# A change to a kernel

A Trainium2 kernel in raw Bass. Each change is traced through the code before it is run; then its result is given, and at the end why.

## The inputs

From the reference program:

~~~python
D_MODEL = 1024
BATCH = 1
SEQ = 1024
DEPTH = 2
GRID_W = 64
CTX_LEN = 256
MLA_HEADS = 8
MLA_NOPE = 64
MLA_ROPE = 32
MLA_V = 64
MLA_QK = MLA_NOPE + MLA_ROPE
MLA_WIDTH = MLA_HEADS * MLA_V
Q_RANK = 256
KV_RANK = 128
SC_WIDTH = 256
SC_K = 3
CF_WIDTH = 256
CF_K = 31
D_MIX = MLA_WIDTH + SC_WIDTH + CF_WIDTH
IN_SPLITS = (Q_RANK, KV_RANK, MLA_ROPE, MLA_WIDTH, SC_WIDTH, SC_WIDTH, SC_WIDTH, SC_WIDTH, 2 * CF_WIDTH, CF_WIDTH)
D_IN = Q_RANK + KV_RANK + MLA_ROPE + MLA_WIDTH + 4 * SC_WIDTH + 3 * CF_WIDTH
ROPE_THETA = 10000.0
Q_BLOCK = 128
EPS = 1e-6
LN_EPS = 1e-5
DEPTH_2 = 1
N_MOD = 6
ADA_SCALE = 0.5
DN_ALPHA = (2 * DEPTH_2) ** 0.25
DN_BETA = (8 * DEPTH_2) ** -0.25
SSD_HEADS = 8
SSD_HEAD_DIM = 64
SSD_INNER = SSD_HEADS * SSD_HEAD_DIM
SSD_GROUPS = 2
SSD_STATE = 128
SSD_CONV = 3
SSD_CHUNK = 128
SSD_XBC = SSD_INNER + 2 * SSD_GROUPS * SSD_STATE
RWKV_HEADS = 4
RWKV_HEAD_DIM = 64
RWKV_WIDTH = RWKV_HEADS * RWKV_HEAD_DIM
RWKV_DECAY_LORA = 64
GLA_HEADS = 4
def setup_inputs(seed=0):
    out = dict(first_inputs(seed))
    for name, value in second_inputs(seed + 1).items():
        if name != "x":
            out[name + "_2"] = value
    return out
def setup_inputs(seed=0):
    import zlib
    import numpy as np
    out = dict(_drawn_inputs(seed))
    spreads = {}
    factors = {'ctx': 3.96,
     'q_norm_w': 8.0,
     'kv_norm_w': 6.849,
     'q_head_norm_w': 8.0,
     'k_head_norm_w': 8.0,
     'cf_conv_b': 5.34,
     'cf_ln_w': 6.617,
     'cf_ln_b': 7.927,
     'cf_pw_b': 4.92,
     'ctx_2': 5.488,
     'c_ctx_2': 6.443,
     'ssd_conv_b_2': 23.3,
     'ssd_dt_bias_2': 81.76,
     'ssd_a_log_2': 2.678,
     'ssd_d_2': 38.528,
     'ssd_norm_w_2': 13.641,
     'rwkv_w2_2': 8.0,
     'rwkv_a0_2': 8.0,
     'rwkv_a2_2': 4.832,
     'rwkv_kk_2': 25.874,
     'rwkv_ka_2': 4.675,
     'rwkv_rk_2': 4.234,
     'rwkv_lnx_w_2': 36.89,
     'rwkv_lnx_b_2': 200.0,
     'gla_gu_2': 5.805,
     'gla_gb_2': 4.408,
     'gla_norm_w_2': 29.616,
     'ln2_b_2': 2.804}
    for name, (base, spread) in spreads.items():
        noise = np.random.default_rng([zlib.crc32(name.encode()), seed]).standard_normal(out[name].shape)
        drawn = base * np.exp(spread * noise) if base else spread * noise
        out[name] = jnp.asarray(drawn.astype(out[name].dtype))
    for name, factor in factors.items():
        out[name] = (out[name] * factor).astype(out[name].dtype)
    return out
~~~

## The kernel

This version passes the check below. Parts that the changes do not touch are left out, as marked.

~~~python
from contextlib import ExitStack, nullcontext
import numpy as np
import concourse.bass as bass
from concourse import mybir
F32 = mybir.dt.float32
U32 = mybir.dt.uint32
I32 = mybir.dt.int32
ALU = mybir.AluOpType
ACT = mybir.ActivationFunctionType
AX = mybir.AxisListType
P = 128
NCTX = 256
NX = 1024
T = NCTX + NX
NT = T // P
D = 1024
KT = D // P
HN = 8
QK = 96
DIN = 2720
NIN = 3504
PW = 1328
CO = 16
XO = 288
TB3 = [(0, 256), (256, 512), (768, 512)]
GRIDW = 64
RCH = 64
# ... lines 28 to 34 stand in the diff
def host_constants():
    parts, at, n = [], {}, 0
    def put(name, a):
        nonlocal n
        a = np.asarray(a, np.float32)
        full = np.zeros((P, a.shape[1]), np.float32)
        full[:a.shape[0]] = a
        parts.append(full)
        at[name] = (n, a.shape[1])
        n += a.shape[1]
    i = np.arange(P)
    r, c = i[:, None], i[None, :]
    put("id", r == c)
    put("ones", np.ones((P, P)))
    put("le", r <= c)
    put("ge", r >= c)
    put("lt", r < c)
    put("gt", r > c)
    half = lambda m: np.concatenate([m[:64, :64], m[:64, :64]], 0)
    put("id64", half(r == c))
    levels = {}
    for s in (1, 2, 4, 8, 16, 32):
        same = (r // (2 * s)) == (c // (2 * s))
        levels["lvu", s] = half(same & ((r // s) % 2 == 0) & ((c // s) % 2 == 1))
        levels["lvl", s] = half(same & ((r // s) % 2 == 1) & ((c // s) % 2 == 0))
        if s > 1:
            put(f"lvu{s}", levels["lvu", s])
            put(f"lvl{s}", levels["lvl", s])
    put("lv1", np.concatenate([levels["lvu", 1], levels["lvl", 1], levels["lvu", 1]], 1))
    put("rm", np.concatenate([half(r < c), half(r > c), half(r < c)], 1))
    put("rpf", np.concatenate([half(r < c), half(r <= c), half(r <= c)], 1))
    put("rpb", np.concatenate([half(r > c), half(r >= c), half(r >= c)], 1))
    for name, C, scale in (("r", RCH, -np.exp(-0.5)), ("g", GCH, 1.0)):
        b = (r // C) == (c // C)
        if name == "g":
            put(name + "le", b & (r <= c))
            put(name + "ge", b & (r >= c))
        lo, hi = r % C < C // 2, r % C >= C // 2
        put(name + "cf", scale * ((b & (r <= c)) * 1.0 - (b & lo)))
        put(name + "cb", scale * ((b & (r >= c)) * 1.0 - (b & hi)))
        nch = P // C
        cc = np.arange(nch)[None, :]
        inb = (r // C) == cc
        for key, first, last in (("sf", lo, hi), ("sb", hi, lo)):
            a, z = (inb & first) * 1.0, (inb & last) * 1.0
            if name == "r":
                u, w = (0, 1) if key == "sf" else (1, 0)
                put("r" + key, scale * np.stack([z[:, w], a[:, u], z[:, u] + a[:, w]], 1))
            else:
                back = slice(None, None, -1 if key == "sb" else 1)
                put("g" + key, scale * np.concatenate([z[:, back], a[:, back]], 1))
    put("iota", np.broadcast_to(c[:, :64], (P, 64)))
    put("thr", np.broadcast_to(128.0 * c[:, :8], (P, 8)))
    room = np.array([CAPS[rank] for rank in TURN])
    put("turn", np.stack([TURN, np.cumsum(room) - room, room], 1))
    put("ip", r)
    put("four", r % 32 == c[:, :32])
    tpos = np.arange(NX)
    inv = 10000.0 ** (-np.arange(8, dtype=np.float32) / 8)
    ang = np.concatenate([(tpos // GRIDW)[:, None] * inv, (tpos % GRIDW)[:, None] * inv], 1).astype(np.float32)
    put("cos", np.cos(ang).reshape(8, P, 16).transpose(1, 0, 2).reshape(P, 128))
    put("sin", np.sin(ang).reshape(8, P, 16).transpose(1, 0, 2).reshape(P, 128))
    return np.concatenate(parts, 1), at
COLUMNS = [("c", "c", None), ("cc", "c_ctx", None)]
COLUMNS += [(f"{n}{l}", a, l) for l in range(2) for n, a in (
    ("bmod", "b_mod"), ("nw", "norm_w"), ("cfb", "cf_conv_b"), ("clw", "cf_ln_w"), ("clb", "cf_ln_b"), ("pwb", "cf_pw_b"),
    ("qn", "q_norm_w"), ("kn", "kv_norm_w"), ("scw", "sc_conv_w"), ("cfw", "cf_conv_w"))]
COLUMNS += [("c2", "c_2", None), ("cc2", "c_ctx_2", None), ("adab", "ada_b_2", 0), ("xcw", "ssd_conv_w_2", 0),
            ("xcb", "ssd_conv_b_2", 0), ("mu", "rwkv_mu_2", 0)]
COLUMNS += [(n, n + "_2", 0) for n in ("ln1_w", "ln1_b", "ln2_w", "ln2_b", "ssd_norm_w", "gla_norm_w")]
def host_columns(shapes):
    at, n = {}, 0
    for name, a, l in COLUMNS:
        at[name] = n
        n += int(np.prod(shapes[a] if l is None else shapes[a][1:])) // P
    return at, n
def lay_columns(inputs):
    return np.concatenate([np.asarray(inputs[a] if l is None else inputs[a][l], np.float32).reshape(-1, P).T for _, a, l in COLUMNS], 1)
def lay_tokens(a):
    return a.T.reshape(KT, P, -1).transpose(1, 0, 2)
def lay_experts(w1, w3, w2):
    up = np.concatenate([w1, w3], 2).reshape(-1, KT, P, 512).transpose(0, 2, 1, 3).reshape(-1, P, 4096)
    down = np.asarray(w2).reshape(-1, 2, P, D).transpose(0, 2, 1, 3).reshape(-1, P, 2048)
    return np.concatenate([up, down], 2)
# ... lines 119 to 137 left out
    def at(self, *name):
        c = self.count
        return c.sem, (1 if c.dry else c.known[self.scope + name])
# ... lines 141 to 154 left out
    def at(self, *name):
        i, v = (0, 16) if self.dry else self.known[name]
        return self.sems[i], v
# ... lines 158 to 200 left out
        ps = ctx.enter_context(nc.psum_tensor("banks", [P, 8 * 512], F32))
# ... lines 202 to 215 left out
def program(nc, A, B, out, ar, ps, sems, known, pe, dve, act, pool, sp):
# ... lines 217 to 221 left out
    points = lambda *s: (TC.of(*s), VC.of(*s), SC.of(*s), GC.of(*s))
# ... lines 223 to 236 left out
    def bank(b, n=512, p=P):
# ... lines 238 to 352 left out
        def __init__(self, sq, rs, mean, banks, opened=None, per_lane=0):
# ... lines 354 to 367 left out
        def __init__(self, S, src, dst, centre, eps, acol, scol, block, room, there, columns=lambda e: None, quick=False):
# ... lines 369 to 505 left out
        def __init__(self, S, plan, src, norms, after, fine=None):
# ... lines 507 to 1022 left out
        def __init__(self, S, wdram, blocks, m, ready, opened=None):
# ... lines 1024 to 1178 left out
        S = f"att{l}"
        Tn, Vn, Sn, Gn = points(S)
# ... lines 1181 to 1203 left out
        def before(n, q, step=1):
# ... lines 1205 to 1404 left out
        before = al.o
# ... lines 1406 to 1423 left out
        ssd_w, gla_w, S = al(512), al(256), al(48)
# ... lines 1425 to 1967 left out
    def rwkv():
# ... lines 1969 to 2022 left out
        class lane:
            def __init__(self, i):
# ... lines 2025 to 2036 left out
                self.WT, self.X1, self.UB, self.q1 = (al(256) for _ in range(4))
# ... lines 2038 to 2146 left out
        def pre_vector(e, n):
# ... lines 2148 to 2153 left out
            if n >= 3 and wanted(*items[n - 3]):
                e.wait_ge(*Gn.at("q1", n - 3))
# ... lines 2156 to 2177 left out
            if want:
                e.wait_ge(*Gn.at("q1", n))
                e.tensor_reduce(BS[:, 40 * d + 4 * ti:40 * d + 4 * ti + 4], h4(b.q1), AX.X, ALU.add).then_inc(Vn.hit("bonus", n), 1)
# ... lines 2181 to 2249 left out
        def pre_gpsimd(e, n):
# ... lines 2251 to 2261 left out
            if want:
                if n >= 3 and wanted(*items[n - 3]):
                    e.wait_ge(*Vn.at("bonus", n - 3))
                e.tensor_tensor(b.q1, R[:, ti, :], b.kd, ALU.mult).then_inc(Gn.hit(), 1)
                e.wait_ge(*Gn.own())
                e.tensor_tensor(b.q1, b.q1, rb[6], ALU.mult).then_inc(Gn.hit("q1", n), 1)
# ... lines 2268 to 2508 left out
    def moe_sparse(m2):
        H2, X2 = H[:, :, NCTX:T], X[:, :, NCTX:T]
        NS, NE, SLOTS = sum(CAPS) // 4, 50, 6
# ... lines 2512 to 2543 left out
        both = ps[:, 512:1536]
# ... lines 2545 to 2564 left out
        hT = [al(256) for _ in range(2)]
# ... lines 2566 to 2568 left out
        class blocks:
            def __init__(self, S, q0, turns, word, counts, ld, st, ahead=0, held=False):
                self.S, self.q0, self.q1, self.ld, self.st = S, q0, q0 + sum(turns) // 4, ld, st
# ... lines 2572 to 2576 left out
                for q in range(q0, self.q1):
# ... lines 2578 to 2585 left out
            def sync(self, e):
# ... lines 2587 to 2590 left out
                for i in range(self.ahead, self.n):
                    if i >= SLOTS:
                        e.wait_ge(*Tn.at("down", self.last[i - SLOTS]))
# ... lines 2594 to 2605 left out
            def gpsimd(self, e):
                S, q0, q1, st = self.S, self.q0, self.q1, self.st
# ... lines 2608 to 2623 left out
                for q in range(q0, q1):
                    if q + 3 < q1:
# ... lines 2626 to 2628 left out
                if not self.held:
                    scatter(q1 - 1)
            def tensor(self, e):
                S, q0, q1, ld, st = self.S, self.q0, self.q1, self.ld, self.st
# ... lines 2633 to 2652 left out
                def turn_h(q):
                    e.wait_ge(*Vn.at("hid", q))
                    if q > q0:
                        e.wait_ge(*Sn.at("hT", q - 1))
# ... lines 2657 to 2659 left out
                def down(q):
                    e.wait_ge(*Sn.at("hT", q))
                    if q > q0:
                        e.wait_ge(*Vn.at("out", q - 1))
                    for n in range(2):
                        for f in range(2):
                            for i, rows in self.parts[q]:
                                o = 4096 + 1024 * f + 512 * n
                                op = e.matmul(OBK[rows, 512 * n:512 * n + 512], hT[(q - q0) % 2][:, P * f:P * f + P][:, rows], slot(i)[:, o:o + 512], start=f == 0, stop=f == 1)
                    op.then_inc(Tn.hit("down", q), 1)
                turn_x(q0)
                for q in range(q0, q1):
# ... lines 2672 to 2674 left out
                    if q + 1 < q1:
                        turn_x(q + 1)
                    if q > q0:
                        down(q - 1)
                turn_h(q1 - 1)
                down(q1 - 1)
            def vector(self, e):
                S, q0, q1, st = self.S, self.q0, self.q1, self.st
# ... lines 2683 to 2688 left out
                def down(q):
                    e.wait_ge(*Tn.at("down", q))
# ... lines 2691 to 2695 left out
                for q in range(q0, q1):
# ... lines 2697 to 2700 left out
                    if q + 1 < q1:
                        turn_x(q + 1)
                    if q > q0:
                        down(q - 1)
                    if self.held and q == q1 - 1:
                        picked(e, q)
                down(q1 - 1)
            def scalar(self, e):
                S, q0, q1 = self.S, self.q0, self.q1
# ... lines 2710 to 2715 left out
                def turn_h(q):
                    e.wait_ge(*Tn.at("th", q))
                    if q >= q0 + 2:
                        e.wait_ge(*Tn.at("down", q - 2))
                    e.activation(hT[(q - q0) % 2], HBK[:, 0:256], ACT.Copy).then_inc(Sn.hit("hT", q), 1)
                turn_x(q0)
                for q in range(q0, q1):
# ... lines 2723 to 2728 left out
                    if q + 1 < q1:
                        turn_x(q + 1)
                turn_h(q1 - 1)
# ... lines 2732 to 2738 left out
        most = blocks("blocks", 0, [CAPS[rank] for rank in TURN], 0, (TC, VC, SC, GC), ld, st, ahead=1, held=True)
        final, held = NS - 1, og[(NS - 1) % 3]
        assert [most.rows[q] for q in range(final - 2, NS)] == [[(most.n - 3 + k, slice(0, P))] for k in range(3)]
        kept, open_ = r_d[(most.n - 1) % 2], r_d[most.n % 2]
# ... lines 2743 to 2751 left out
        def kept_sync(e, ld, scope):
            row_bcast_to(e, ld, w2r, A["ln2_w_2"][0], scope, "w")
            row_bcast_to(e, ld, b2r, A["ln2_b_2"][0], scope, "b")
            for i in range(8):
                ld.turn(e)
                e.dma_start(r1[i], kept[P * i:P * i + P, :]).then_inc(ld.hit(scope, "kept", i), 16)
# ... lines 2758 to 3011 left out
        def shared_tensor(e):
# ... lines 3013 to 3022 left out
            for q in range(9):
# ... lines 3024 to 3034 left out
                if q:
                    p = q - 1
                    e.wait_ge(*Vn.at("hid", p))
                    if p:
                        e.wait_ge(*Sn.at("hT", p - 1))
                    else:
                        e.wait_ge(*SC.of("route").at("score", 1))
                    for f in range(2):
                        op = e.transpose(HBK[:, P * f:P * f + P], shd[p % 2][:, P * f:P * f + P], ident)
                    op.then_inc(Tn.hit("turn", p), 1)
                    turn_rows("X", p)
                    e.wait_ge(*Sn.at("hT", p))
                    if p:
                        e.wait_ge(*Vn.at("out", p - 1))
                    for n in range(2):
                        for f in range(2):
                            op = e.matmul(OBK[:, 512 * n:512 * n + 512], shT[p % 2][:, P * f:P * f + P], shw2[:, f, 512 * n:512 * n + 512], start=f == 0, stop=f == 1)
                    op.then_inc(Tn.hit("down", p), 1)
                    yield
        def shared_scalar(e):
            Tn, Vn, Sn, Gn = points("shared")
            def rows_out(kind, ti):
                n = turn_at[kind, ti]
                e.wait_ge(*Tn.at("turned", n))
                if ti >= 2 and kind == "H":
                    e.wait_ge(*ld.at("route", "h", ti - 2))
                elif ti >= 2:
                    e.wait_ge(*Vn.at("sum", ti - 2))
                e.activation((stg if kind == "H" else xst)[ti % 2], both, ACT.Copy, scale=1.0 if kind == "H" else ALPHA).then_inc(Sn.hit("turned", n), 1)
            for q in range(9):
                if q < 8:
                    rows_out("H", q)
                    if q == 0:
                        yield
                    e.wait_ge(*Tn.at("up", q))
                    if q >= 2:
                        e.wait_ge(*Vn.at("hid", q - 2))
                    e.activation(ssg[q % 2], ABK2[q % 2][:, 0:256], ACT.Silu).then_inc(Sn.hit("silu", q), 1)
                if q:
                    p = q - 1
                    e.wait_ge(*Tn.at("turn", p))
                    if p >= 2:
                        e.wait_ge(*Tn.at("down", p - 2))
                    e.activation(shT[p % 2], HBK[:, 0:256], ACT.Copy).then_inc(Sn.hit("hT", p), 1)
                    rows_out("X", p)
                yield
        def shared_vector(e):
            Tn, Vn, Sn, Gn = points("shared")
            for q in range(9):
                if q < 8:
                    e.wait_ge(*Sn.at("silu", q))
                    if q >= 2:
                        e.wait_ge(*Tn.at("turn", q - 2))
                    e.tensor_tensor(shd[q % 2], ssg[q % 2], ABK2[q % 2][:, 256:512], ALU.mult).then_inc(Vn.hit("hid", q), 1)
                if q:
                    p = q - 1
                    e.wait_ge(*Tn.at("down", p))
                    if p >= 2:
                        e.wait_ge(*ld.at("shared", "r", p - 2))
                    e.wait_ge(*Vn.own())
                    e.tensor_tensor(sog[p % 2], OBK, g2r, ALU.mult).then_inc(Vn.hit("out", p), 1)
                    e.wait_ge(*Sn.at("turned", turn_at["X", p]))
                    e.wait_ge(*Vn.own())
                    e.tensor_tensor(sog[p % 2], sog[p % 2], xst[p % 2], ALU.add).then_inc(Vn.hit("sum", p), 1)
                yield
        shared_products = shared_tensor(pe)
        third_out(early_sync, early_tensor, early_vector, early_gpsimd, scores, shared_products)
        route_sync(sp), route_tensor(pe), route_vector(dve), route_scalar(act), route_gpsimd(pool)
        gate()
        rest_counts = [count(f"rest_{n}_done") for n in ("tensor", "vector", "scalar", "gpsimd")]
        rld, rst = landing("rest_loaded"), landing("rest_stored")
        rest = blocks("rest", NS, [4] * NE, 1, rest_counts, rld, rst)
        more = lambda e: e.If(e.value_load(nt[0:1, :].bitcast(I32), min_val=0, max_val=NE) > 0)
        def all_before(e):
            Tn, Vn, Sn, Gn = most.points()
            e.wait_ge(*Tn.at("down", final))
            e.wait_ge(*Vn.at("out", final))
            e.wait_ge(*Sn.at("hT", final))
            for q in range(final):
                for n in range(len(most.rows[q])):
                    e.wait_ge(*st.at("blocks", "r", q, n))
            for name in [("w",), ("b",)] + [("kept", i) for i in range(8)]:
                e.wait_ge(*ld.at("end", *name))
        def rest_tensor(e):
            with more(e):
                all_before(e)
                rest.tensor(e)
        def rest_vector(e):
            with more(e):
                all_before(e)
                rest.vector(e)
                Tn, Vn, Sn, Gn = rest.points()
                e.wait_ge(*rst.at("rest", "held"))
                for q in rest.rows:
                    for n in range(len(rest.rows[q])):
                        e.wait_ge(*rst.at("rest", "r", q, n))
                e.wait_ge(*Tn.at("down", rest.q1 - 1))
                e.memset(held, 0.0).then_inc(Vn.hit(), 1)
                e.memset(pick, 0.0).then_inc(Vn.hit("empty"), 1)
        def rest_scalar(e):
            with more(e):
                all_before(e)
                rest.scalar(e)
        def rest_gpsimd(e):
            with more(e):
                all_before(e)
                rst.turn(e)
                e.indirect_dma_start(kept, bass.IndirectOffsetOnAxis(ap=LB[:, final, 0:1].bitcast(U32), axis=0), held, None, compute_op=ALU.add).then_inc(rst.hit("rest", "held"), 16)
                e.wait_ge(*rst.at("rest", "held"))
                rest.gpsimd(e)
        def rest_sync(e):
            with more(e):
                all_before(e)
                rest.sync(e)
                for c in rest_counts[0:3]:
                    e.wait_ge(c.sem, 1 if dry else c.n)
                for s, v in rst.landed():
                    e.wait_ge(s, v)
                kept_sync(e, rld, "rest")
                for s, v in rld.landed():
                    e.wait_ge(s, v)
        summed = (3, 6)
        pair = lambda i: ps[:, 1024 * ((i + 1) % 4):1024 * ((i + 1) % 4) + 1024]
        base = [pair(i) if i in summed else rr[i] for i in range(8)]
        def end_sync(e):
            Tn, Vn, Sn, Gn = points("end")
            for n in range(len(most.rows[final - 1])):
                e.wait_ge(*st.at("blocks", "r", final - 1, n))
            for i in range(8):
                ld.turn(e)
                e.dma_start(rr[i], open_[P * i:P * i + P, :]).then_inc(ld.hit("end", "open", i), 16)
            for i in range(8):
                e.wait_ge(*Vn.at("done", i))
                ld.turn(e)
                e.dma_start(out[0][P * i:P * i + P, :], r1[i]).then_inc(ld.hit("end", "out", i), 16)
        def end_tensor(e):
            Tn, Vn, Sn, Gn = points("end")
            e.wait_ge(*VC.of("blocks").at("picked", final))
            e.wait_ge(*VC.of("blocks").at("out", final))
            for i in range(8):
                e.wait_ge(*ld.at("end", "kept", i))
                if i >= 4:
                    e.wait_ge(*Vn.at("done" if i - 4 in summed else "both", i - 4))
                halves = [slice(512 * n, 512 * n + 512) for n in range(2)]
                for c in halves:
                    e.matmul(pair(i)[:, c], ident, r1[i][:, c], start=True, stop=False)
                    op = e.matmul(pair(i)[:, c], pick[:, P * i:P * i + P], held[:, c], start=False, stop=i not in summed)
                if i in summed:
                    e.wait_ge(*ld.at("end", "open", i))
                    for c in halves:
                        op = e.matmul(pair(i)[:, c], ident, rr[i][:, c], start=False, stop=True)
                op.then_inc(Tn.hit("both", i), 1)
        def end_vector(e):
            Tn, Vn, Sn, Gn = points("end")
            e.memset(eps, 1e-5).then_inc(Vn.hit("eps"), 1)
            def added(i):
                e.wait_ge(*Tn.at("both", i))
                e.wait_ge(*ld.at("end", "open", i))
                e.tensor_tensor(rr[i], pair(i), rr[i], ALU.add).then_inc(Vn.hit("both", i), 1)
            def last(i):
                if i == 0:
                    e.wait_ge(*ld.at("end", "w"))
                    e.wait_ge(*ld.at("end", "b"))
                e.wait_ge(*Sn.at("root", i))
                e.reciprocal(sd[:, i:i + 1], sd[:, i:i + 1]).then_inc(Vn.hit(), 1)
                e.scalar_tensor_tensor(r1[i], base[i], less[:, i:i + 1], w2r, ALU.add, ALU.mult).then_inc(Vn.hit(), 1)
                e.wait_ge(*Vn.own())
                e.scalar_tensor_tensor(r1[i], r1[i], sd[:, i:i + 1], b2r, ALU.mult, ALU.add).then_inc(Vn.hit("done", i), 1)
            added(0), added(1)
            for i in range(8):
                last(i)
                if i + 2 < 8 and i + 2 not in summed:
                    added(i + 2)
        def end_scalar(e):
            Tn, Vn, Sn, Gn = points("end")
            for i in range(8):
                e.wait_ge(*(Tn if i in summed else Vn).at("both", i))
                if i == 0:
                    e.wait_ge(*Vn.at("eps"))
                e.activation(junk[0], base[i], ACT.Identity, accum_out=less[:, i:i + 1]).then_inc(Sn.hit(), 1)
                e.wait_ge(*Sn.own())
                e.activation(less[:, i:i + 1], less[:, i:i + 1], ACT.Identity, scale=-1.0 / D).then_inc(Sn.hit(), 1)
                e.wait_ge(*Sn.own())
                e.activation(junk[1], base[i], ACT.Square, bias=less[:, i:i + 1], accum_out=sd[:, i:i + 1]).then_inc(Sn.hit(), 1)
                e.wait_ge(*Sn.own())
                e.activation(sd[:, i:i + 1], sd[:, i:i + 1], ACT.Sqrt, scale=1.0 / D, bias=eps).then_inc(Sn.hit("root", i), 1)
# ... lines 3221 to 3274 left out
        for g, at, of in ((0, 0, 8), (2, 8, 32)):
# ... lines 3276 to 3439 left out
    def second_to_third(ended):
# ... lines 3441 to 3466 left out
        def gpsimd(e):
# ... lines 3468 to 3472 left out
            for k in range(KT):
                e.wait_ge(*Vn.at("kept", k))
# ... lines 3475 to 3477 left out
        def convolve(e):
            Tn, Vn, Sn, Gn = points("in2")
            cw, lo, hi = cols["xcw"], CO, XO + NX
            for k in range(KT):
                e.tensor_scalar(X[:, k, NCTX:T], X[:, k, NCTX:T], ALPHA, None, ALU.mult).then_inc(Vn.hit("kept", k), 1)
# ... lines 3483 to 3591 left out
~~~

## The check

Each version is built for the chip and then run in the instruction-level simulator with its race detector on. The run must end, and the outputs must be finite and agree with the reference within bounds. A version can fail by a data race, a semaphore race, a deadlock, NaN or inf, wrong values, a read of memory that it has not written, or a refusal by the build. The simulator fills memory that was never written with NaN and refuses most reads of bytes that still belong to an earlier tile.

## Change 1, to the kernel above

~~~diff
--- before.py
+++ after.py
@@ -28,7 +28,7 @@
 GCH = 32
 XR, HR, ST, WB, WORK, VEC = 0, 10240, 20480, 24576, 24576, 49200
 ARENA = 52900
-CAPS = [15, 12, 11] + [9] * 3 + [8] * 3 + [7] * 5 + [6] * 6 + [5] * 10 + [4] * 13 + [3] * 12 + [2] * 9
+CAPS = [11, 10, 8] + [8] * 2 + [7] * 4 + [7] * 5 + [6] * 6 + [5] * 10 + [4] * 13 + [3] * 12 + [2] * 9
 TURN = [rank for pair in zip(range(32), range(63, 31, -1)) for rank in pair]
 SEGS = {"ga": (416, 512), "si": (928, 256), "sb": (1184, 256), "sc": (1440, 256), "gb": (1696, 256),
         "ca": (1952, 256), "cg": (2208, 256), "gc": (2464, 256)}
~~~

### Trace

1. The diff has one hunk. `CAPS`, the row units allowed per load rank, changes for ranks 0 to 8: 15,12,11,9,9,9,8,8,8 becomes 11,10,8,8,8,7,7,7,7. Through it change the `turn` constant, `NS`, `final`, `held = og[(NS - 1) % 3]`, and the block layout of `most`. No instruction is added and no wait is removed.

2. Length and divisibility. The new list has 3+2+4+5+6+10+13+12+9 = 64 entries, as before (3+3+3+5+6+10+13+12+9 = 64). `TURN` pairs ranks 0..31 with 63..32, so `CAPS[rank]` stays in range. The new sum is 29+16+28+35+36+50+52+36+18 = 300; the old is 316. `NS = sum(CAPS) // 4` goes from 79 to 75, both exact, so no partial block is dropped.

3. Is the order still descending? 11,10,8,8,8,7,...,7,6: yes. `turn` is built from `np.cumsum(room) - room` on the same list, so the device table and the built blocks agree.

4. Does the assert on the last three blocks hold? The last turns are ranks 30,33,31,32, each with cap 4. They start at units 284, 288, 292, 296, all multiples of 4. Blocks 72, 73, 74 each hold one expert, `slice(0,P)`. With one load per turn `most.n` is 64, and these are loads 61, 62, 63. The assert is met.

5. Do the front blocks get a new shape? Old start phases for turns 0 to 6: 0,3,1,1,3,2,0. New: 11 at 0, 2 at unit 11 (phase 3), 10 at 13 (phase 1), 2 at 23 (phase 3), 8 at 25 (phase 1), 2 at 33 (phase 1), 8 at 35 (phase 3), 2 at 43, 8 at 45, 2 at 53 (phase 1), 7 at 55 (phase 3), 2 at 62 (phase 2), 7 at 64, 2 at 71, 7 at 73, 2 at 80 (phase 0), 7 at 82, 2 at 89, ending at 91. The old front ends at 107. Both are phase 3, so all later turns repeat the old layout four blocks earlier.

6. Is there a new row slice for `OBK[rows, ...]`? A cap of 2 at phase 1 puts three loads in a block; the old list has that too, at unit 29. A load that fills the last three units of a block existed as well (12 at unit 17). The full slice and the other starts also occur. No new operand shape appears.

7. Weight slots. With six slots, load i waits `Tn.at("down", self.last[i - SLOTS])`. A block needs at most three loads, so a block's loads never wait on that block itself. First trips: loads 0 to 5 go without a slot wait; load 6 (8 units at 35) waits for load 0, whose last block is 2, long before block 8. The last load 63 waits for load 57. No cycle.

8. Rotating buffers. Final was 78, now 74: `hT` index 0 in both. `held` was `og[0]` and is now `og[2]`. Does the tail follow? `end_tensor`, `rest_vector` and `rest_gpsimd` all name `held`, and the index is derived. Whether `og[2]` lies under `rr`, `r1` or `pick` sits in omitted lines and cannot be settled. `kept` and `open_` use `most.n`, still 64.

9. Capacity. Do tokens above 352 for the top expert get lost? `rest = blocks("rest", NS, [4] * NE, 1, ...)` gives up to 50 extra blocks of 128 rows, entered when `nt` > 0. `thr` has eight thresholds to 896; if an expert holds at most 1024 tokens, overflow is at most 1024-224 = 800 for ranks 0 to 13, seven blocks. If routing were eight choices per token, eight experts holding all 1024 tokens would need 6+6+18+21 = 51 blocks, one over `NE`; drawn inputs should be far from this.

10. Is the rest path ordered where printed? `all_before` waits for `down`, `out`, `hT` of `final`, every scatter before it, and the kept loads. The held add is waited on before `rest.gpsimd`. Vector waits for it, for all rest stores and for the last `down` before `e.memset(held, 0.0)`. Sync waits for the counts and stores before `kept_sync` reloads `r1`. How the end phase is held behind that reload is in omitted lines.

11. Weighing: counts, phases, assert and slots all close. The riskiest new access is `held` at `og[2]`, closed as far as printed by `held = og[(NS - 1) % 3]` and by `end_tensor` waiting for `out` and `picked` of `final`. The remaining risk is overflow entering the rest branch more often, possibly wrong values or a race there. The forecast is a pass.

Verdict before the run: it passes the check (chance of passing: 77 in 100).

### Result

The version failed with a data race.

~~~text
PsumBankConflict: PSUM bank conflict (core 0): DVE READ(banks) and the earlier PE WRITE(banks) both use PSUM bank 5, partitions 0-31, and nothing orders them: the earlier instruction is PE instruction #16512 and engine DVE is only synchronized with PE instructions through #16504.
Prior Instruction I-36953 :  PE Matmult out=[dt.float32@banks_set+2560:[[4096, 128], [1, 512]]] in=[dt.float32@arena_set+48061:[[52900, 128], [1, 512]], dt.float32@arena_set+30848:[[52900, 128], [1, 128]]] start_tensor_calc=False stop_tensor_calc=True tile_size=(128, 128) tile_position=(0, 0)  update:S[tensor_done]++1
Current Instruction I-38303 : DVE TensorTensor wait:S[rest_stored1]>=208 out=[dt.float32@arena_set+46525:[[52900, 128], [1, 1024]]] in=[dt.float32@banks_set+2560:[[4096, 128], [1, 1024]], dt.float32@arena_set+37821:[[52900, 128], [1, 1024]]] op=AluOpType.mult  update:S[rest_vector_done]++1
~~~

## Trying a fix

DVE is in the `rest` branch, multiplying `OBK`, which starts at bank 5, and waiting on `rest_stored1`. The earlier PE write counts on `tensor_done`: it is the second `pick`/`held` product of `pair(1)` in `end_tensor`, at column 2560. Eight matmuls, four for each of `pair(0)` and `pair(1)`, separate #16504 from #16512, so #16504 is likely the last `down` of `rest`. `end_tensor` waits only for `blocks` and the first `kept` loads, all complete before the branch. The smaller `CAPS` line sends overflow into the branch, exposing this old gap. PE must wait inside the branch for the reload of `w`, `b` and `kept`. `rest_sync` issues that after vector's last count, and it also protects `r1`, `pick` and `held`. DVE and ACT follow through `both`.

~~~diff
--- before.py
+++ after.py
@@ -3120,4 +3120,6 @@
                 all_before(e)
                 rest.tensor(e)
+                for name in [("w",), ("b",)] + [("kept", i) for i in range(8)]:
+                    e.wait_ge(*rld.at("rest", *name))
         def rest_vector(e):
             with more(e):
~~~

PE can then start `end_tensor` only after SP has seen every tensor, vector and scalar count of `rest` and the reload has landed. No cycle arises, since PE's last counted matmul precedes the waits. The waits stay inside the branch, so the untaken path is unchanged. Remaining risks are the names recorded by `row_bcast_to`, a further race or wrong values in this newly entered branch, and left-out ordering. These weigh less than the direct cure. Chance of passing: 77 in 100.

The patched version passed the check.

The run confirms that PE's wait for the reload removes the race; it was not run on a chip. This cures the fault; each product of the end phase now also waits for reloads that it does not read, those of `w`, `b` and the other `kept` rows. "waits only for `blocks` and the first `kept` loads" holds only up to `pair(2)`: later `i` add `open`, `both` or `done`. Nor need those counts be complete when PE enters the branch: `all_before` waits for them inside it. `e.memset(eps, 1e-5)` does not follow `both`. That SP waits for vector's last count rests on left-out counter code.

## Why change 1 failed

A wait on a count that work before a conditional branch raises orders nothing that another engine does inside the branch. Each engine enters and leaves `more(e)` by itself, and `rest_tensor` ended without waiting for DVE or SP. The waits inside `all_before` concern `most` and the first loads. What protected the lines before the change was evidently that larger caps left the branch untaken.

A chip would be harmed: nothing holds PE back, so the product in `OBK` can be overwritten before DVE has read it, and the Trainium skill's PSUM page says a TensorE write beside a VectorE read of one bank and quadrant is not arbitrated.

The trace in hindsight. Step 10 went wrong. It listed the waits inside the branch and then said "How the end phase is held behind that reload is in omitted lines", although `end_tensor` and its waits are printed. None names `rest` or `rld`, and the four values of `pair(i)` cover all eight banks, so `OBK` had to be overlapped wherever it lies.

Step 11 called `held` closed, as far as printed, by waits for `out` and `picked` of `final`. Those belong to `most` and say nothing about `e.memset(held, 0.0)` in the branch. PE could also have used the old `r1` and uncleared `pick`; no run showed that effect. The step did name a race in the branch as the remaining risk, but did not follow it into the end phase.

Step 9 asked about overflow but checked only its room, not the order after the branch. The counts in steps 2 and 5 hold. The original kernel has the same missing wait. The patched version keeps the lower caps and supplies it.

To carry over. When a change, to a capacity or to anything else, can turn on a conditional branch that the passing run skipped, check for each engine that the code after the branch waits, directly or through another engine, for the other engines' work inside it wherever the two touch the same bytes or the same PSUM bank. Waits on counts that work before the branch raises do not order what other engines do in it.
